# A change to a kernel

A Trainium2 kernel in Tile for eight cores. Each change is traced through the code before it is run; then its result is given, and at the end why.

## The inputs

From the reference program:

~~~python
D_MODEL = 1024
BATCH = 1
SEQ = 1024
DEPTH = 1
CHUNK = 64
MEM_TOKENS = 256
SSM_WIDTH = D_MODEL // 2
SSM_GROUP_CH = 16
SSM_GROUPS = SSM_WIDTH // SSM_GROUP_CH
SSM_STATE = 64
FOX_WIDTH = D_MODEL - SSM_WIDTH
FOX_HEAD_DIM = 64
FOX_HEADS = FOX_WIDTH // FOX_HEAD_DIM
Q_BLOCK = 128
IN_PROJ_COLS = SSM_WIDTH + 3 * FOX_WIDTH + FOX_HEADS
XA_HEADS = 4
XA_HEAD_DIM = D_MODEL // XA_HEADS
FFN_HIDDEN = int(math.ceil(8 * D_MODEL / 3 / 256) * 256)
RMS_EPS = 1e-6
NEG_INF = -1e30
DT_MIN = 1e-3
DT_MAX = 1e-1
kernel_name = "hybrid_s5_fox_memxattn_block"
~~~

The reference program's inputs, by name, type and shape, before any split over the cores:

~~~text
x: bfloat16 [1, 1024, 1024]
mem: bfloat16 [1, 256, 1024]
mix_pre_g: bfloat16 [1024]
w_in: bfloat16 [1024, 2056]
ssm_a_re: bfloat16 [32, 64]
ssm_a_im: bfloat16 [32, 64]
ssm_log_dt: bfloat16 [32]
ssm_b_re: bfloat16 [32, 64, 16]
ssm_b_im: bfloat16 [32, 64, 16]
ssm_c_re: bfloat16 [32, 16, 64]
ssm_c_im: bfloat16 [32, 16, 64]
ssm_d: bfloat16 [512]
ssm_glu_w: bfloat16 [512, 512]
ssm_glu_b: bfloat16 [512]
fox_f_bias: bfloat16 [8]
ssm_out_g: bfloat16 [512]
fox_out_g: bfloat16 [512]
w_out: bfloat16 [1024, 1024]
mix_post_g: bfloat16 [1024]
xa_pre_g: bfloat16 [1024]
mem_g: bfloat16 [1024]
xa_wq: bfloat16 [1024, 1024]
xa_wkv: bfloat16 [1024, 2048]
xa_wo: bfloat16 [1024, 1024]
xa_post_g: bfloat16 [1024]
ffn_pre_g: bfloat16 [1024]
w_gate: bfloat16 [1024, 2816]
w_up: bfloat16 [1024, 2816]
w_down: bfloat16 [2816, 1024]
ffn_post_g: bfloat16 [1024]
~~~

## The kernel

This version passes the check below. Parts that the changes do not touch are left out, as marked.

~~~python
import math
from contextlib import ExitStack
import concourse.bass as bass
import concourse.tile as tile
from concourse import mybir
BF = mybir.dt.bfloat16
FH = mybir.dt.float16
F32 = mybir.dt.float32
ALU = mybir.AluOpType
ACT = mybir.ActivationFunctionType
AX = mybir.AxisListType
P = 128
TWO_PI = 6.2831845
MAGIC = 12582912.0
EPS = 1e-6
NCORES = 8
HID = 2816
def input_shard_spec():
    eight = ("core_a", "core_b", "hbm")
    four = ("core_a", "core_b")
    return {
        "mem": (None, "hbm", None),
        "ssm_a_re": (eight, None),
        "ssm_a_im": (eight, None),
        "ssm_log_dt": (eight,),
        "ssm_b_re": (eight, None, None),
        "ssm_b_im": (eight, None, None),
        "ssm_c_re": (eight, None, None),
        "ssm_c_im": (eight, None, None),
        "ssm_d": (eight,),
        "fox_f_bias": (eight,),
        "xa_wq": (None, four),
        "xa_wo": (four, None),
    }
def bc(ap, axis, n):
    u = ap.unsqueeze(axis)
    shape = list(u.shape)
    shape[axis] = n
    return u.broadcast_to(shape)
def kernel(tc: tile.TileContext, ins: dict, outs: list) -> None:
    nc = tc.nc
    with nc.allow_non_contiguous_dma(reason="small parameter loads"):
        _body(tc, ins, outs)
def _body(tc, ins, outs):
    nc = tc.nc
    V, S, G, T, Y = nc.vector, nc.scalar, nc.gpsimd, nc.tensor, nc.sync
    out = outs[0]
    groups = [list(range(NCORES))]
    ctx = ExitStack()
    with ctx:
        per = ctx.enter_context(tc.sbuf_pool(name="per", bufs=1))
        ps = ctx.enter_context(tc.psum_pool(name="ps", bufs=1))
        def bank(shape, dt=F32, name="bk"):
            return ps.tile(shape, dt, name=name, tag="s", bufs=3)
        def mbank(shape, dt=F32, name="mb"):
            return ps.tile(shape, dt, name=name, tag="m", bufs=1)
        def wide(shape, dt=F32, name="wd"):
            return ps.tile(shape, dt, name=name, tag="w", bufs=2)
        pidS = S.partition_id()
        pidY = Y.partition_id()
        ident = per.tile([P, P], BF, name="ident")
        idh = per.tile([P, P], FH, name="idh")
        wo_all = per.tile([P, 8, 1024], BF, name="wo_all", tag="wout")
        wos = wo_all[:, 0:4]
        wof = wo_all[:, 4:8]
        glw = per.tile([64, 8, 512], BF, name="glw", tag="glw")
        mn_all = per.tile([P, 8, 2048], FH, name="mn_all", tag="mnall")
        gt = per.tile([64, 8, P], FH, name="gt")
        fx = per.tile([P, 8, 64], FH, name="fx")
        xown = per.tile([P, 1024], BF, name="xown")
        g_mpost = per.tile([P, 1024], BF, name="g_mpost")
        g_xpost = per.tile([P, 1024], BF, name="g_xpost")
        g_fpost = per.tile([P, 1024], BF, name="g_fpost")
        gains = per.tile([P, 32], F32, name="gains")
        gmem, gxa, gffn = gains[:, 0:8], gains[:, 8:16], gains[:, 16:24]
        gso, gfo = gains[:, 24:28], gains[:, 28:32]
        glb = per.tile([1, 512], BF, name="glb")
        ones = per.tile([P, P], BF, name="ones")
        mhalf = per.tile([P, 8], F32, name="mhalf")
        coll = ctx.enter_context(ExitStack())
        early_stack = ExitStack()
        ea = early_stack.enter_context(tc.sbuf_pool(name="early", bufs=1))
        xp = early_stack.enter_context(tc.sbuf_pool(name="xp", bufs=1))
        wr = ea.tile([P, 8, 4, 64], BF, name="wr", tag="rot")
        wf = ea.tile([P, 8, 1], BF, name="wf")
        gmn = ea.tile([8, P], BF, name="gmn")
        gn = ea.tile([32, P], BF, name="gn")
        par = ea.tile([64, 136], BF, name="par")
        c_b = ea.tile([64, 2, 64], BF, name="c_b")
        row = ea.tile([1, 4], BF, name="row")
        row2 = ea.tile([1, 65], BF, name="row2")
        win = ins["w_in"].rearrange("(k p) c -> p k c", p=P)
        x = ins["x"]
        xq = []
        for i in range(4):
            xq.append(xp.tile([P, 2, 1024], BF, name=f"x{i}", offset=i * 4096))
        def load_x(i):
            Y.dma_start(out=xq[i][:],
                        in_=x[0, i * 256:(i + 1) * 256, :].rearrange("(t p) c -> p t c", p=P))
        def load_w(b):
            S.dma_start(out=wr[:, :, b], in_=win[:, :, bass.ds(pidS * 64 + b * 512, 64)])
        def rstd_of(dst, ssq, n, eps):
            w = ssq.shape[1]
            tmp = per.tile([P, w], F32, name="ms", tag="ms", bufs=4)
            G.tensor_scalar(out=tmp[:], in0=ssq, scalar1=1.0 / n, scalar2=eps,
                            op0=ALU.mult, op1=ALU.add)
            G.tensor_tensor(out=dst, in0=tmp[:], in1=mhalf[:, 0:w], op=ALU.pow)
        def rstd_of2(dst, sa, sb, eps):
            tmp = per.tile([P, 1], F32, name="ms1", tag="ms", bufs=4)
            G.tensor_scalar(out=tmp[:], in0=sa, scalar1=sb, scalar2=eps,
                            op0=ALU.add, op1=ALU.add)
            G.tensor_tensor(out=dst, in0=tmp[:], in1=mhalf[:, 0:1], op=ALU.pow)
        def early(shape, dt, name, **kw):
            return ea.tile(shape, dt, name=name, **kw)
        def t2k(name):
            return ea.tile([P, 512], F32, name=name, tag="t2k", bufs=4)
        def frac_neg(dst, src, tmp):
            V.tensor_scalar(out=tmp, in0=src, scalar1=MAGIC, scalar2=None, op0=ALU.add)
            V.scalar_tensor_tensor(out=dst, in0=tmp, scalar=MAGIC, in1=src,
                                   op0=ALU.subtract, op1=ALU.subtract)
        order = ctx.enter_context(ExitStack())
        order.enter_context(tc.manual_schedule(engines={
            mybir.EngineType.PE, mybir.EngineType.Activation, mybir.EngineType.DVE,
            mybir.EngineType.Pool, mybir.EngineType.SP}))
        load_x(0)
        load_x(1)
        Y.dma_start(out=gmn[:], in_=ins["mix_pre_g"].rearrange("(k p) -> k p", p=P))
        def load_wy(b):
            Y.dma_start(out=wr[:, :, b], in_=win[:, :, bass.ds(pidY * 64 + b * 512, 64)])
        xt = [xq[i // 2][:, i % 2] for i in range(8)]
        G.memset(ident[:], 0.0)
        G.affine_select(out=ident[:], in_=ident[:], compare_op=ALU.not_equal, fill=1.0,
                        base=0, pattern=[[-1, P]], channel_multiplier=1)
        G.dma_start(out=row[:], in_=ins["ssm_log_dt"][:].unsqueeze(0))
        G.dma_start(out=par[:, 0:4], in_=ins["ssm_a_re"].rearrange("g n -> n g"))
        G.dma_start(out=par[:, 4:8], in_=ins["ssm_a_im"].rearrange("g n -> n g"))
        G.dma_start(out=par[:, 8:72].rearrange("p (g j) -> p g j", g=4),
                    in_=ins["ssm_b_re"].rearrange("g n j -> n g j"))
        G.dma_start(out=par[:, 72:136].rearrange("p (g j) -> p g j", g=4),
                    in_=ins["ssm_b_im"].rearrange("g n j -> n g j"))
        for i in (2, 3):
            G.dma_start(out=xq[i][:],
                        in_=x[0, i * 256:(i + 1) * 256, :].rearrange("(t p) c -> p t c", p=P))
        G.dma_start(out=c_b[:, 0], in_=ins["ssm_c_re"].rearrange("g i n -> (g i) n"))
        G.dma_start(out=c_b[:, 1], in_=ins["ssm_c_im"].rearrange("g i n -> (g i) n"))
        ssx = early([P, 8], F32, "ssx")
        rsx = early([P, 8], F32, "rsx")
        xT = xp.tile([P, 8, 1024], BF, name="xT", offset=16384)
        rB = early([P, 2, 512], F32, "rB")
        qa = early([69, 1024], FH, "qa")
        ka = early([69, 1024], FH, "ka")
        uT = early([P, 1024], FH, "uT")
        vN = early([P, 8, 65], FH, "vN")
        fN = early([P, 8], F32, "fN")
        idf = early([P, P], F32, "idf")
        idd = early([64, 2, 64], BF, "idd")
        sgn = early([P, 1], F32, "sgn")
        dph = early([P, 1], F32, "dph")
        dph2 = early([P, 1], F32, "dph2")
        scl = early([P, 1], F32, "scl")
        scl2 = early([P, 1], F32, "scl2")
        hpi = early([P, 1], F32, "hpi")
        o8 = early([P, 8], F32, "o8")
        kc = early([P, 8, 5], FH, "kc")
        qc = early([P, 8, 5], FH, "qc")
        V.memset(ones[:], 1.0)
        V.memset(mhalf[:], -0.5)
        V.memset(vN[:, :, 64:65], 1.0)
        V.memset(sgn[0:64], 1.0)
        V.memset(sgn[64:128], -1.0)
# ... lines 171 to 175 left out
        V.memset(qc[:, :, 2:5], 32.0)
        V.tensor_scalar(out=dph2[:], in0=dph[:], scalar1=0.25, scalar2=None, op0=ALU.add)
        V.tensor_scalar(out=scl[:], in0=sgn[:], scalar1=-TWO_PI, scalar2=None, op0=ALU.mult)
        V.tensor_scalar(out=scl2[:], in0=sgn[:], scalar1=TWO_PI, scalar2=None, op0=ALU.mult)
        V.tensor_copy(out=idh[:], in_=ident[:])
        V.tensor_copy(out=idf[:], in_=ident[:])
        V.tensor_copy(out=idd[:], in_=bc(ident[0:64, 0:64], 1, 2))
# ... lines 183 to 206 left out
        for g in range(4):
            V.tensor_copy(out=pin[64:128, g, 7], in_=ident[64:128, 64 + g * 16:80 + g * 16])
        cc = coll.enter_context(tc.collective(
            replica_groups=groups, shared_outs=[mn_all[:], gt[:], fx[:]], sems=3))
        sem_mn, sem_gt, sem_fx = cc.sems
        wAh = early([P, 8, P], FH, "wAh")
        wBh = early([P, 8, 64], FH, "wBh")
        wVh = early([P, 8, 65], FH, "wVh")
        gmix = early([P, 8], F32, "gmix")
        def square_x(tt):
            sq = per.tile([P, 1024], BF, name="sq", tag="sqj", bufs=2)
            S.activation(out=sq[:], in_=xt[tt], func=ACT.Square, accum_out=ssx[:, tt:tt + 1])
        def xpose(tt):
            tp = bank([P, 8, P], BF, "tp")
            for k in range(8):
                T.transpose(out=tp[:, k], in_=xt[tt][:, k * 128:(k + 1) * 128], identity=ident[:])
            return tp
        def xevac(tt, tp):
            V.tensor_copy(out=xT[:, :, tt * 128:(tt + 1) * 128], in_=tp[:])
        pab = [wide([P, 2, 512], F32, "pab") for _ in range(2)]
        def passA(g):
            for k in range(8):
                T.matmul(out=pab[g][:, 0], lhsT=wAh[:, k], rhs=xT[:, k, g * 512:g * 512 + 512],
                         start=k == 0, stop=k == 7)
        def passB(g):
            for k in range(8):
                T.matmul(out=pab[g][0:64, 1], lhsT=wBh[:, k], rhs=xT[:, k, g * 512:g * 512 + 512],
                         start=k == 0, stop=k == 7)
        def passV(g):
            pv = bank([P, 4, 65], F32, "pv")
            for j in range(4):
                tt = 4 * g + j
                for k in range(8):
                    T.matmul(out=pv[:, j], lhsT=xT[:, k, tt * 128:(tt + 1) * 128],
                             rhs=wVh[:, k], start=k == 0, stop=k == 7)
            return pv
        def stats_x(g):
            gs = slice(4 * g, 4 * g + 4)
            rstd_of(rsx[:, gs], ssx[:, gs], 1024, EPS)
        def rows_x(g):
            rbp = bank([P, 512], F32, "rbp")
            for j in range(4):
                T.matmul(out=rbp[:, j * 128:(j + 1) * 128], lhsT=bc(rsx[:, 4 * g + j], 1, P),
                         rhs=idf[:], start=True, stop=True)
            S.copy(out=rB[:, g], in_=rbp[:])
        def evac_u(g):
            V.tensor_tensor(out=uT[64:128, g * 512:g * 512 + 512], in0=pab[g][64:128, 0],
                            in1=rB[64:128, g], op=ALU.mult)
        def evac_q(g):
            V.tensor_tensor(out=qa[0:64, g * 512:g * 512 + 512], in0=pab[g][0:64, 0],
                            in1=rB[0:64, g], op=ALU.mult)
        def evac_k(g):
            V.tensor_tensor(out=ka[0:64, g * 512:g * 512 + 512], in0=pab[g][0:64, 1],
                            in1=rB[0:64, g], op=ALU.mult)
        def evac_f(g, pv):
            gs = slice(4 * g, 4 * g + 4)
            V.tensor_tensor(out=fN[:, gs], in0=pv[:, :, 64], in1=rsx[:, gs], op=ALU.mult)
        def evac_v(g, pv):
            gs = slice(4 * g, 4 * g + 4)
            V.tensor_tensor(out=vN[:, gs, 0:64], in0=pv[:, :, 0:64], in1=bc(rsx[:, gs], 2, 64),
                            op=ALU.mult)
        junk = early([P, 1], F32, "junk")
        def preload(func):
            S.activation(out=junk[:], in_=hpi[:], func=func)
        def warm(n):
            wp = mbank([P, 512], F32, "wp")
            for _ in range(n):
                T.matmul(out=wp[:], lhsT=ones[:], rhs=bc(ones[:], 1, 4), start=True, stop=True)
        def evac_vs(g, pv):
            for j in range(4):
                S.activation(out=vN[:, 4 * g + j, 0:64], in_=pv[:, j, 0:64], func=ACT.Copy,
                             scale=rsx[:, 4 * g + j:4 * g + j + 1])
        prm = early([P, 205], F32, "prm")
        are, aim = prm[:, 0:4], prm[:, 4:8]
# ... lines 281 to 291 left out
        NA = 4 * 9
# ... lines 293 to 312 left out
        Y.dma_start(out=row2[:, 0:64], in_=ins["ssm_d"][:].unsqueeze(0))
        Y.dma_start(out=row2[:, 64:65], in_=ins["fox_f_bias"][:].unsqueeze(0))
        load_wy(3)
        Y.dma_start(out=wf[:], in_=win[:, :, bass.ds(pidY + 2048, 1)])
# ... lines 317 to 325 left out
        Y.dma_start(out=mem[:], in_=ins["mem"][0])
        Y.dma_start(out=wq[:], in_=ins["xa_wq"].rearrange("(k p) c -> p k c", p=P))
        wkv = ins["xa_wkv"].rearrange("(k p) c -> p k c", p=P)
        Y.dma_start(out=wk[:], in_=wkv[:, :, bass.ds((pidY // 2) * 256, 256)])
        Y.dma_start(out=wv[:], in_=wkv[:, :, bass.ds((pidY // 2) * 256 + 1024, 256)])
        Y.dma_start(out=wo[:], in_=ins["xa_wo"].rearrange("(k p) c -> p k c", p=P))
        Y.dma_start(out=glb[:], in_=ins["ssm_glu_b"][:].unsqueeze(0))
        Y.dma_start(out=glw[:], in_=ins["ssm_glu_w"].rearrange("(r p) c -> p r c", p=64))
        Y.dma_start(out=wo_all[:], in_=ins["w_out"].rearrange("(k p) c -> p k c", p=P))
        Y.dma_start(out=xown[:], in_=x[0, bass.ds(pidY * 128, 128), :])
        Y.dma_start(out=g_mpost[:], in_=ins["mix_post_g"][:].partition_broadcast(P))
        Y.dma_start(out=g_xpost[:], in_=ins["xa_post_g"][:].partition_broadcast(P))
        Y.dma_start(out=g_fpost[:], in_=ins["ffn_post_g"][:].partition_broadcast(P))
        wgd = ins["w_gate"].rearrange("(k p) c -> p k c", p=P)
        HC = [(i * 512, min(512, HID - i * 512)) for i in range(6)]
        wud = ins["w_up"].rearrange("(k p) c -> p k c", p=P)
        wg0 = per.tile([P, 8, 512], BF, name="wg0")
        wu0 = per.tile([P, 8, 512], BF, name="wu0")
        wgc, wuc = [wg0], [wu0]
        Y.dma_start(out=wg0[:], in_=wgd[:, :, 0:512])
        Y.dma_start(out=wu0[:], in_=wud[:, :, 0:512])
# ... lines 347 to 352 left out
        T.matmul(out=pp[:, 0:136], lhsT=idd[:].rearrange("p h n -> p (h n)"), rhs=par[:],
                 start=True, stop=True)
        T.matmul(out=pp[:, 136:140], lhsT=ones[0:1], rhs=row[:], start=True, stop=True)
        V.tensor_copy(out=prm[:, 0:140], in_=pp[:, 0:140])
        square_x(2)
        square_x(3)
        S.activation(out=dtt[:], in_=ldt, func=ACT.Exp)
        square_x(4)
        tp4 = xpose(4)
        xevac(4, tp4)
        V.tensor_mul(out=lam[:], in0=are, in1=dtt[:])
        V.scalar_tensor_tensor(out=th[:], in0=aim, scalar=1.0 / (2 * math.pi), in1=dtt[:],
                               op0=ALU.mult, op1=ALU.mult)
        V.tensor_tensor(out=rk3, in0=bc(lam[:], 2, 9), in1=bc(kk[:], 1, 4), op=ALU.mult)
        V.tensor_scalar(out=tmp4[:], in0=th[:], scalar1=MAGIC, scalar2=None, op0=ALU.add)
        tp5 = xpose(5)
        xevac(5, tp5)
        S.activation(out=rk[:], in_=rk[:], func=ACT.Exp)
        stats_x(0)
        G.tensor_tensor(out=den[:], in0=are, in1=are, op=ALU.mult)
        G.tensor_tensor(out=w4[:], in0=aim, in1=aim, op=ALU.mult)
        G.tensor_tensor(out=den[:], in0=den[:], in1=w4[:], op=ALU.add)
        G.memset(onf[:], 1.0)
        G.memset(tri[:], 1.0)
        G.affine_select(out=tri[:], in_=tri[:], compare_op=ALU.is_ge, fill=0.0, base=0,
                        pattern=[[1, P]], channel_multiplier=-1)
        gps = mbank([P, 8], BF, "gps")
        T.transpose(out=gps[:], in_=gmn[:], identity=ident[0:8, 0:8])
        V.tensor_copy(out=gmix[:], in_=gps[:])
        V.scalar_tensor_tensor(out=thn[:], in0=tmp4[:], scalar=MAGIC, in1=th[:],
                               op0=ALU.subtract, op1=ALU.subtract)
        tp6 = xpose(6)
        xevac(6, tp6)
        V.tensor_scalar(out=ph8[:], in0=thn[:], scalar1=-8.0, scalar2=None, op0=ALU.mult)
        V.tensor_scalar(out=th[:], in0=thn[:], scalar1=-1.0, scalar2=None, op0=ALU.mult)
        tp7 = xpose(7)
        V.scalar_tensor_tensor(out=wAh[:, :, 0:64], in0=wr[:, :, 1], scalar=0.125,
                               in1=bc(gmix[:], 2, 64), op0=ALU.mult, op1=ALU.mult)
        G.tensor_tensor(out=wAh[:, :, 64:128], in0=wr[:, :, 0], in1=bc(gmix[:], 2, 64), op=ALU.mult)
        V.tensor_scalar(out=tmp4[:], in0=ph8[:], scalar1=MAGIC, scalar2=None, op0=ALU.add)
        V.tensor_tensor(out=a0, in0=bc(th[:], 2, 9), in1=bc(kk[:], 1, 4), op=ALU.mult)
        xevac(7, tp7)
        V.scalar_tensor_tensor(out=phr[:], in0=tmp4[:], scalar=MAGIC, in1=ph8[:],
                               op0=ALU.subtract, op1=ALU.subtract)
        V.tensor_scalar(out=a1, in0=a0, scalar1=dph[:, 0:1], scalar2=None, op0=ALU.add)
        V.tensor_scalar(out=a0, in0=a0, scalar1=dph2[:, 0:1], scalar2=None, op0=ALU.add)
        V.tensor_scalar(out=arg[:, 2 * NA:2 * NA + 4], in0=th[:], scalar1=0.25, scalar2=None,
                        op0=ALU.add)
        V.tensor_copy(out=arg[:, 2 * NA + 4:2 * NA + 8], in_=th[:])
        frac_neg(sc[:], arg[:], argt[:])
        square_x(5)
        G.tensor_tensor(out=rot[:, 1].rearrange("p (g c) -> p g c", g=4), in0=bc(phr[:], 2, P),
                        in1=bc(ch[:], 1, 4), op=ALU.mult)
        G.tensor_tensor(out=wVh[:, :, 0:64], in0=wr[:, :, 3], in1=bc(gmix[:], 2, 64), op=ALU.mult)
        G.tensor_tensor(out=wVh[:, :, 64:65], in0=wf[:], in1=bc(gmix[:], 2, 1), op=ALU.mult)
        rows_x(0)
        passA(0)
        S.activation(out=sc[:], in_=sc[:], func=ACT.Sin, scale=-TWO_PI)
        rtm = t2k("rtm")
        rfr = t2k("rfr")
        rab = t2k("rab")
        V.tensor_scalar(out=rtm[:], in0=rot[:, 1], scalar1=MAGIC, scalar2=None, op0=ALU.add)
        V.scalar_tensor_tensor(out=rfr[:], in0=rtm[:], scalar=MAGIC, in1=rot[:, 1],
                               op0=ALU.subtract, op1=ALU.subtract)
        passA(1)
        square_x(6)
        square_x(7)
        S.activation(out=rab[:], in_=rfr[:], func=ACT.Abs)
        S.activation(out=rot[:, 1], in_=rfr[:], func=ACT.Sin, scale=scl2[:, 0:1])
        S.activation(out=rot[:, 0], in_=rab[:], func=ACT.Sin, scale=-TWO_PI, bias=hpi[:, 0:1])
        G.tensor_copy(out=cdup[:], in_=bc(c_b[:], 2, 2))
        G.memset(mq[:], 0.0)
        G.affine_select(out=mq[:], in_=mq[:], compare_op=ALU.is_ge, fill=-1e30, base=0,
                        pattern=[[-1, P]], channel_multiplier=1)
        G.memset(mk[:], 0.0)
        G.affine_select(out=mk[:], in_=mk[:], compare_op=ALU.is_ge, fill=-1e30, base=0,
                        pattern=[[1, P]], channel_multiplier=-1)
# ... lines 430 to 432 left out
        def us_sel(hf):
            cs = slice(64 * hf, 64 * hf + 64)
            for g in range(4):
                pf = pin[64:128, g].rearrange("p b j -> p (b j)")
                for k in range(8):
                    T.matmul(out=us_ps[:, g, cs], lhsT=pf[:, (7 - k) * 16:(7 - k) * 16 + 128],
                             rhs=u8[:, 7 - k, cs], start=k == 0, stop=k == 7)
        t1 = early([P, 4, 9], F32, "t1")
        t2 = early([P, 4, 9], F32, "t2")
# ... lines 442 to 446 left out
        V.reciprocal(out=den[:], in_=den[:])
        V.tensor_mul(out=abr[:], in0=rk3[:, :, 1], in1=sc[:, 2 * NA:2 * NA + 4])
        V.tensor_mul(out=abi[:], in0=rk3[:, :, 1], in1=sc[:, 2 * NA + 4:2 * NA + 8])
        V.tensor_scalar(out=den[:], in0=den[:], scalar1=sgn[:, 0:1], scalar2=None, op0=ALU.mult)
        V.tensor_scalar(out=abr[:], in0=abr[:], scalar1=-1.0, scalar2=None, op0=ALU.add)
        V.tensor_mul(out=u4[:], in0=abi[:], in1=aim)
        V.tensor_mul(out=fim[:], in0=abi[:], in1=are)
        V.tensor_mul(out=fre[:], in0=abr[:], in1=are)
        V.tensor_mul(out=v4[:], in0=abr[:], in1=aim)
        V.tensor_mul(out=t2[:], in0=rk3, in1=sc[:, NA:2 * NA].rearrange("p (g k) -> p g k", g=4))
        V.tensor_add(out=fre[:], in0=fre[:], in1=u4[:])
        V.tensor_sub(out=fim[:], in0=fim[:], in1=v4[:])
        V.tensor_mul(out=t1[:], in0=rk3, in1=sc[:, 0:NA].rearrange("p (g k) -> p g k", g=4))
        V.tensor_mul(out=fre[:], in0=fre[:], in1=den[:])
        V.tensor_mul(out=fim[:], in0=fim[:], in1=den[:])
# ... lines 462 to 465 left out
        V.tensor_tensor(out=bbi[:], in0=bc(fre[:], 2, 16), in1=bim, op=ALU.mult)
        V.tensor_tensor(out=w64[:], in0=bc(fim[:], 2, 16), in1=bre, op=ALU.mult)
        V.tensor_tensor(out=bbr[:], in0=bc(fre[:], 2, 16), in1=bre, op=ALU.mult)
        V.tensor_tensor(out=u64[:], in0=bc(fim[:], 2, 16), in1=bim, op=ALU.mult)
        V.tensor_add(out=bbi[:], in0=bbi[:], in1=w64[:])
        V.tensor_sub(out=bbr[:], in0=bbr[:], in1=u64[:])
# ... lines 472 to 478 left out
        T.transpose(out=cps[:, 128:160], in_=gn[:], identity=ident[0:32, 0:32])
        rows_x(1)
        S.copy(out=cT[:].rearrange("p r n -> p (r n)"), in_=cps[:, 0:128])
        S.copy(out=gains[:], in_=cps[:, 128:160])
# ... lines 483 to 488 left out
        G.tensor_tensor(out=hu4, in0=bc(bbi[:], 2, 8), in1=bc(t2[:, :, 0:8], 3, 16), op=ALU.mult)
        V.tensor_tensor(out=hh4, in0=bc(bbr[:], 2, 8), in1=bc(t1[:, :, 0:8], 3, 16), op=ALU.mult)
        V.tensor_sub(out=hb[:].rearrange("p g c -> p (g c)"), in0=hh[:], in1=hu[:])
        cre = bc(cT[:, 0].rearrange("p (g i) -> p g i", g=4), 2, 9)
        cim = bc(cT[:, 1].rearrange("p (g i) -> p g i", g=4), 2, 9)
        ga = early([P, 4, 9, 16], F32, "ga")
        gb = early([P, 4, 9, 16], F32, "gb")
        gc = early([P, 4, 9, 16], F32, "gc")
        gd = early([P, 4, 9, 16], F32, "gd", tag="wAh")
        dec = early([P, 4, P], F32, "dec")
        G.tensor_copy(out=dec[:], in_=bc(rk3[:, :, 8], 2, P))
        G.memset(dec[:, :, 0:1], 0.0)
        G.tensor_tensor(out=gb[:], in0=cim, in1=bc(t2[:], 3, 16), op=ALU.mult)
        G.tensor_tensor(out=wBh[:], in0=wr[:, :, 2], in1=bc(gmix[:], 2, 64), op=ALU.mult)
        V.tensor_copy(out=ex[:, :, 7], in_=hb[:, :, 0:16])
        evac_u(1)
        evac_f(0, pv0)
        evac_vs(0, pv0)
        V.tensor_tensor(out=ga[:], in0=cre, in1=bc(t1[:], 3, 16), op=ALU.mult)
        hps = mbank([P, 4, P], BF, "hps")
        for g in range(4):
            T.transpose(out=hps[:, g], in_=hb[:, g], identity=ident[:])
        bm = early([P, 4, 192], BF, "bm")
        V.tensor_copy(out=bm[:, :, 0:128], in_=hps[:])
        S.copy(out=bm[:, :, 128:192], in_=hps[:, :, 0:64])
        us_sel(1)
        us = early([P, 4, P], FH, "us")
        S.copy(out=us[:], in_=us_ps[:])
        pd = mbank([P, 65], F32, "pd")
        T.matmul(out=pd[:], lhsT=ones[0:1], rhs=row2[:], start=True, stop=True)
# ... lines 519 to 522 left out
        G.tensor_tensor(out=dg[:].rearrange("p g (t i) -> p g t i", t=8), in0=bc(adiag[:], 1, 4),
                        in1=bc(d_b.rearrange("p (g i) -> p g i", g=4), 2, 8), op=ALU.mult)
        V.tensor_sub(out=gp[:, :, 7:16], in0=ga[:], in1=gb[:])
        evac_q(0)
        G.tensor_tensor(out=gc[:, :, 1:9], in0=cre[:, :, 1:9], in1=bc(t2[:, :, 1:9], 3, 16), op=ALU.mult)
        G.tensor_tensor(out=gd[:, :, 1:9], in0=cim[:, :, 1:9], in1=bc(t1[:, :, 1:9], 3, 16), op=ALU.mult)
        G.tensor_tensor(out=gc[:, :, 1:9], in0=gc[:, :, 1:9], in1=gd[:, :, 1:9], op=ALU.add)
        G.tensor_scalar(out=cm2[:], in0=gc[:, :, 1:9], scalar1=scl[:, 0:1],
                        scalar2=1.0 / TWO_PI, op0=ALU.mult, op1=ALU.mult)
# ... lines 532 to 544 left out
        sq = per.tile([P, 1024], BF, name="sq", tag="sqj", bufs=2)
        S.activation(out=sq[:], in_=mem[:], func=ACT.Square, accum_out=ssm_[:])
        rstd_of(rsm[:], ssm_[:], 1024, EPS)
        preload(ACT.Softplus)
        z0 = t2k("z0")
        z1 = t2k("z1")
        zz = t2k("zz")
        nc0 = early([P, 8], F32, "nc0")
        V.tensor_tensor(out=z0[:], in0=w0[:], in1=rot[:, 0], op=ALU.mult)
        V.tensor_tensor(out=z1[:], in0=w1[:], in1=rot[:, 1], op=ALU.mult)
        evac_f(1, pv1)
        evac_q(1)
        lf = early([P, 8], F32, "lf")
        li = early([P, 8], F32, "li")
        S.activation(out=lf[:], in_=fN[:], func=ACT.Softplus, scale=-1.0, bias=nfb[:, 0:1])
        evac_vs(1, pv1)
        preload(ACT.Gelu_apprx_tanh)
        memT = xp.tile([P, 8, P], FH, name="memT", offset=4096)
# ... lines 563 to 565 left out
        for k in range(8):
            S.activation(out=memT[:, k], in_=mtp[:, k], func=ACT.Copy, scale=gmem[:, k:k + 1])
        passB(0)
        V.tensor_add(out=z0[:], in0=z0[:], in1=z1[:])
        V.tensor_tensor_scan(out=li[:], data0=o8[:], data1=lf[:], initial=0.0, op0=ALU.mult,
                             op1=ALU.add)
        V.tensor_sub(out=li[:], in0=li[:], in1=lf[:])
        cps2 = bank([P, 8], F32, "cps2")
        T.matmul(out=cps2[:], lhsT=tri[:], rhs=lf[:], start=True, stop=False)
        T.matmul(out=cps2[:], lhsT=onf[:], rhs=li[:], start=False, stop=True)
        V.tensor_tensor_scan(out=zz[:], data0=dec[:].rearrange("p g c -> p (g c)"), data1=z0[:],
                             initial=0.0, op0=ALU.mult, op1=ALU.add)
        zc = early([P, 4, P], BF, "zc")
        zs = early([P, 4, P], BF, "zs")
# ... lines 580 to 598 left out
        fsend = xp.tile([P, 8, 64], FH, name="fsend", offset=30720)
# ... lines 600 to 602 left out
        def smax(qt):
# ... lines 604 to 606 left out
            elif qt == 1:
                sm = sm0[0][:, 128:512]
            else:
                sm = bank([P, 512], F32, "sm")
                sm0.append(sm)
# ... lines 612 to 620 left out
        def qrows_v(hf):
            hs = slice(4 * hf, 4 * hf + 4)
            V.tensor_scalar(out=qc[:, hs, 0], in0=mx[:, hs], scalar1=-1.0 / 32, scalar2=None, op0=ALU.mult)
            V.scalar_tensor_tensor(out=qc[:, hs, 1], in0=mx[:, hs], scalar=-1.0 / 32, in1=qc[:, hs, 0],
                                   op0=ALU.mult, op1=ALU.subtract)
        def qrows(hf):
            qp = bank([P, 512], F32, "qp")
            for j in range(4):
                T.matmul(out=qp[64:69, j * 128:(j + 1) * 128], lhsT=qc[:, 4 * hf + j],
                         rhs=idh[:], start=True, stop=True)
            S.copy(out=qa[64:69, hf * 512:hf * 512 + 512], in_=qp[64:69])
        def scores(hf, kt):
            q0 = max(kt * 128, hf * 512)
            n = hf * 512 + 512 - q0
            diag = kt * 128 >= hf * 512
            st = bank([P, 512], F32, "st")
            T.matmul(out=st[:, 0:n], lhsT=ka[:, kt * 128:(kt + 1) * 128],
                     rhs=qa[:, q0:q0 + n], start=True, stop=not diag)
            if diag:
                T.matmul(out=st[:, 0:128], lhsT=ident[:], rhs=mk[:], start=False, stop=True)
            pt = xp.tile([P, 512], FH, name=f"pt{hf}_{kt}", offset=16384 + 1024 * (4 * hf + kt))
            S.activation(out=pt[:, 512 - n:512], in_=st[:, 0:n], func=ACT.Exp)
            pts[hf, kt] = pt
        def values(hf):
            hs = slice(4 * hf, 4 * hf + 4)
            ov = bank([P, 4, 65], F32, "ov")
            for j in range(4):
                qt = 4 * hf + j
                for kt in range(qt + 1):
                    T.matmul(out=ov[:, j], lhsT=pts[hf, kt][:, j * 128:(j + 1) * 128],
                             rhs=vN[:, kt], start=kt == 0, stop=kt == qt)
            V.reciprocal(out=rs8[:, hs], in_=ov[:, :, 64])
            V.tensor_tensor(out=fsend[:, hs], in0=ov[:, :, 0:64], in1=bc(rs8[:, hs], 2, 64),
                            op=ALU.mult)
        wqT = xp.tile([P, 2, 1024], FH, name="wqT", offset=0)
        def wq_t(dt):
            wtp = mbank([P, 8, P], BF, "wtp")
            for k in range(8):
                T.transpose(out=wtp[:, k], in_=wq[:, k, dt * 128:(dt + 1) * 128], identity=ident[:])
            S.copy(out=wqT[:, dt].rearrange("p (k q) -> p k q", k=8), in_=wtp[:])
        gT = xp.tile([64, 1024], FH, name="gT", offset=28672)
        g8 = gT[:].rearrange("p (c t) -> p t c", t=8)
        def unselect(hf):
            go = bank([P, 4, P], F32, "go")
            for t in range(4 * hf, 4 * hf + 4):
                pf = pot[:, t].rearrange("p b i -> p (b i)")
                for g in range(4):
                    T.matmul(out=go[0:64, t - 4 * hf], lhsT=pf[:, (3 - g) * 16:(3 - g) * 16 + 64],
                             rhs=ygl[:, g], start=g == 0, stop=g == 3)
            V.tensor_copy(out=g8[:, 4 * hf:4 * hf + 4], in_=go[0:64])
        kvT = xp.tile([P, 4, P], FH, name="kvT", offset=6144)
        mn = xp.tile([P, 2048], FH, name="mn", offset=8192)
        def m_half(hf, ring):
            mp = ring([P, 4, P], F32, "mp")
            for j in range(4):
                k = 4 * hf + j
                for dt in range(2):
                    T.matmul(out=mp[:, j], lhsT=wqT[:, dt, k * 128:(k + 1) * 128],
                             rhs=kvT[:, dt], start=dt == 0, stop=dt == 1)
            V.tensor_tensor(out=mn[:, hf * 512:hf * 512 + 512].rearrange("p (j m) -> p j m", j=4),
                            in0=mp[:], in1=gB[:, hf], op=ALU.mult)
        def n_half(hf):
            np_ = bank([P, 512], F32, "np_")
            for dt in range(2):
                T.matmul(out=np_[:], lhsT=kvT[:, 2 + dt], rhs=wo[:, dt, hf * 512:hf * 512 + 512],
                         start=dt == 0, stop=dt == 1)
            V.tensor_scalar(out=mn[:, 1024 + hf * 512:1536 + hf * 512], in0=np_[:],
                            scalar1=rsm[:, 0:1], scalar2=None, op0=ALU.mult)
# ... lines 689 to 696 left out
        def toeplitz(g):
            exf = ex[:, g].rearrange("p b j -> p (b j)")
            gpf = gp[:, g].rearrange("p b i -> p (b i)")
            T.matmul(out=tz[:, g], lhsT=ident[:], rhs=dg[:, g], start=True, stop=False)
            for k in range(8):
                T.matmul(out=tz[:, g], lhsT=exf[:, (7 - k) * 16:(7 - k) * 16 + 128],
                         rhs=gpf[:, k * 16:k * 16 + 128], start=False, stop=k == 7)
        toeplitz(0)
        toeplitz(1)
        qrows_v(0)
        smax(6)
        smax(7)
        qrows_v(1)
        toeplitz(2)
        toeplitz(3)
        tzs = early([P, 4, P], BF, "tzs")
        S.copy(out=tzs[:], in_=tz[:])
        qrows(0)
        wq_t(1)
        kvp = mbank([P, 4, P], F32, "kvp")
        def kv_mm(i, w):
            for dt in range(2):
                for k in range(8):
                    T.matmul(out=kvp[:, 2 * i + dt], lhsT=w[:, k, dt * 128:(dt + 1) * 128],
                             rhs=memT[:, k], start=k == 0, stop=k == 7)
        kv_mm(0, wk)
        qrows(1)
        yps = bank([P, 4, P], F32, "yps")
        for g in range(4):
            T.matmul(out=yps[:, g], lhsT=tzs[:, g], rhs=us[:, g], start=True, stop=False)
            T.matmul(out=yps[:, g, 1:128], lhsT=gp[:, g, 8:16].rearrange("p b i -> p (b i)"),
                     rhs=zc[:, g, 0:127], start=False, stop=False)
            T.matmul(out=yps[:, g, 1:128], lhsT=cm2[:, g].rearrange("p b i -> p (b i)"),
                     rhs=zs[:, g, 0:127], start=False, stop=True)
        ygl = early([P, 4, P], FH, "ygl")
        S.activation(out=ygl[:], in_=yps[:], func=ACT.Gelu_apprx_tanh)
        preload(ACT.Exp)
        kv_mm(1, wv)
        V.tensor_copy(out=kvT[:], in_=kvp[:])
        scores(0, 0)
        scores(0, 1)
        unselect(0)
        scores(0, 2)
        scores(0, 3)
        scores(1, 0)
        unselect(1)
        cc.remote_dma_broadcast_einops(gt[:], gT[:], remote_sem=sem_gt,
                                       rearrange="R p (S t) -> S p R t")
        scores(1, 1)
        rbm = mbank([P, P], F32, "rbm")
        T.matmul(out=rbm[:], lhsT=bc(rsm[:, 0], 1, P), rhs=idf[:], start=True, stop=True)
        gB = early([P, 2, 4, P], F32, "gB", tag="rot")
        V.tensor_tensor(out=gB[:].rearrange("p a b m -> p (a b) m"), in0=bc(rbm[:], 1, 8),
                        in1=bc(gxa, 2, P), op=ALU.mult)
        scores(1, 2)
        values(0)
        scores(1, 3)
        m_half(0, mbank)
        scores(1, 4)
        scores(1, 5)
        scores(1, 6)
        m_half(1, mbank)
        scores(1, 7)
        values(1)
        cc.remote_dma_broadcast_einops(fx[:], fsend[:], remote_sem=sem_fx,
                                       rearrange="R p S c -> S p R c")
        n_half(0)
        n_half(1)
        cc.remote_dma_broadcast_einops(mn_all[:], mn[:], remote_sem=sem_mn, repeat="R p c -> S p R c")
        cc.wait_inc(sem_gt, 16, acquire=[gt[:]])
        glpw = wide([P, 2, 512], F32, "glpw")
        glp, gnp = glpw[:, 0], glpw[:, 1]
        def glu_mm(lo, hi):
            for r in range(lo, hi):
                T.matmul(out=glp, lhsT=gt[:, r], rhs=glw[:, r], start=False, stop=r == 7)
        T.matmul(out=glp, lhsT=ones[0:1], rhs=glb[:], start=True, stop=False)
        glu_mm(0, 8)
        for r in range(8):
            T.matmul(out=gnp[:, r * 64:(r + 1) * 64], lhsT=gt[:, r], rhs=idh[0:64, 0:64],
                     start=True, stop=True)
        cc.wait_inc(sem_fx, 16, acquire=[fx[:]])
        cc.wait_inc(sem_mn, 16, acquire=[mn_all[:]])
        coll.close()
        early_stack.close()
        ph = ctx.enter_context(tc.sbuf_pool(name="ph", bufs=1, reuse_waits="tile"))
        la = ctx.enter_context(tc.sbuf_pool(name="late", bufs=1, reuse_waits="tile"))
        off = 0
        loads = {}
        for i, (c0, cn) in list(enumerate(HC))[1:]:
            for lst, src, nm in ((wgc, wgd, "wg"), (wuc, wud, "wu")):
                t = la.tile([P, 8, cn], BF, name=f"{nm}{i}", offset=off)
                off += 16 * cn
                if len(lst) == 1 and nm == "wg":
                    G.memset(t[:, 0, 0:1], 0.0)
                loads[nm, i] = (t, src[:, :, c0:c0 + cn])
                lst.append(t)
        wdd = ins["w_down"].rearrange("(k p) c -> p k c", p=P)
        def load_gu(i):
            for nm in ("wg", "wu"):
                t, src = loads[nm, i]
                Y.dma_start(out=t[:], in_=src)
        def wd(kt):
            if kt < 8:
                return wd0[:, kt]
            return wd1[:, kt - 8] if kt < 12 else wd2[:, kt - 12]
        load_gu(1)
        st2 = ph.tile([P, 2], F32, name="st2")
        rr2 = ph.tile([P, 2], F32, name="rr2")
        sg = ph.tile([P, 512], BF, name="sg")
        S.activation(out=sg[:], in_=glp, func=ACT.Tanh, scale=0.5)
        ys = ph.tile([P, 512], FH, name="ys")
        V.scalar_tensor_tensor(out=ys[:], in0=sg[:], scalar=1.0, in1=gnp, op0=ALU.add, op1=ALU.mult)
        ytp = bank([P, 4, P], FH, "ytp")
        for k in range(4):
            T.transpose(out=ytp[:, k], in_=ys[:, k * 128:(k + 1) * 128], identity=idh[:])
        ysT = ph.tile([P, 4, P], FH, name="ysT")
        V.tensor_tensor(out=ysT[:], in0=ytp[:], in1=bc(gso, 2, P), op=ALU.mult)
        sq = per.tile([P, 1024], BF, name="sq", tag="sqj", bufs=2)
        S.activation(out=sq[:, 0:512], in_=ys[:], func=ACT.Square, accum_out=st2[:, 0:1])
        rstd_of(rr2[:, 0:1], st2[:, 0:1], 512, 4 * EPS)
        pA = [wide([P, 512], F32, "pA") for _ in range(2)]
        for hf in range(2):
            for k in range(4):
                T.matmul(out=pA[hf][:], lhsT=ysT[:, k],
                         rhs=wos[:, k, hf * 512:hf * 512 + 512], start=k == 0, stop=k == 3)
        zA = ph.tile([P, 1024], F32, name="zA")
        fxf = fx[:].rearrange("p r c -> p (r c)")
        ftp = mbank([P, 4, P], FH, "ftp")
        for k in range(4):
            T.transpose(out=ftp[:, k], in_=fxf[:, k * 128:(k + 1) * 128], identity=idh[:])
        fT = ph.tile([P, 4, P], FH, name="fT")
        V.tensor_tensor(out=fT[:], in0=ftp[:], in1=bc(gfo, 2, P), op=ALU.mult)
        sq = per.tile([P, 1024], BF, name="sq", tag="sqj", bufs=2)
        S.activation(out=sq[:, 0:512], in_=fxf, func=ACT.Square, accum_out=st2[:, 1:2])
        rstd_of(rr2[:, 1:2], st2[:, 1:2], 512, EPS)
        for hf in range(2):
            S.activation(out=zA[:, hf * 512:hf * 512 + 512], in_=pA[hf][:],
                         func=ACT.Copy, scale=rr2[:, 0:1])
        pB = [bank([P, 512], F32, "pB") for _ in range(2)]
        for hf in range(2):
            for k in range(4):
                T.matmul(out=pB[hf][:], lhsT=fT[:, k],
                         rhs=wof[:, k, hf * 512:hf * 512 + 512], start=k == 0, stop=k == 3)
        warm(16)
        wd0 = per.tile([P, 8, 1024], BF, name="wd0", tag="wout")
        wd1 = per.tile([P, 4, 1024], BF, name="wd1", tag="glw")
        wd2 = per.tile([P, 10, 1024], BF, name="wd2", tag="mnall")
        Y.dma_start(out=wd0[:, 0:4], in_=wdd[:, 0:4])
        load_gu(2)
        Y.dma_start(out=wd0[:, 4:8], in_=wdd[:, 4:8])
        load_gu(3)
        Y.dma_start(out=wd1[:], in_=wdd[:, 8:12])
        load_gu(4)
        load_gu(5)
        Y.dma_start(out=wd2[:, 0:4], in_=wdd[:, 12:16])
        Y.dma_start(out=wd2[:, 4:10], in_=wdd[:, 16:22])
        rst = ph.tile([P, 8], F32, name="rst")
        ss = ph.tile([P, 16], F32, name="ss")
        sidx = [0]
        def postnorm(zsrc, res, gpost, name, out_dt=FH):
            i = sidx[0]
            sidx[0] += 1
            zg = ph.tile([P, 1024], F32, name="zg", tag="zg", bufs=1)
            for hf in range(2):
                sl = slice(hf * 512, hf * 512 + 512)
                z = zsrc(hf)
                sq = per.tile([P, 1024], BF, name="sq", tag="sqj", bufs=2)
                S.activation(out=sq[:, 0:512], in_=z, func=ACT.Square, scale=1.0 / 32,
                             accum_out=ss[:, 2 * i + hf:2 * i + hf + 1])
                V.tensor_tensor(out=zg[:, sl], in0=z, in1=gpost[:, sl], op=ALU.mult)
            rstd_of2(rst[:, i:i + 1], ss[:, 2 * i:2 * i + 1], ss[:, 2 * i + 1:2 * i + 2], EPS)
            xn = ph.tile([P, 1024], out_dt, name=name, tag=name)
            for hf in range(2):
                sl = slice(hf * 512, hf * 512 + 512)
                V.scalar_tensor_tensor(out=xn[:, sl], in0=zg[:, sl], scalar=rst[:, i:i + 1],
                                       in1=res[:, sl], op0=ALU.mult, op1=ALU.add)
            return xn
        def z1(hf):
            sl = slice(hf * 512, hf * 512 + 512)
            V.scalar_tensor_tensor(out=zA[:, sl], in0=pB[hf][:], scalar=rr2[:, 1:2], in1=zA[:, sl],
                                   op0=ALU.mult, op1=ALU.add)
            return zA[:, sl]
        x1 = postnorm(z1, xown, g_mpost, "x1")
        def pre_transpose(xn, gain, name):
            i = sidx[0]
            sidx[0] += 1
            hT = ph.tile([P, 8, P], FH, name=name, tag="hT", bufs=1)
            for hf in range(2):
                sl = slice(hf * 512, hf * 512 + 512)
                tp = bank([P, 4, P], FH, "tph")
                for j in range(4):
                    T.transpose(out=tp[:, j], in_=xn[:, hf * 512 + j * 128:hf * 512 + (j + 1) * 128],
                                identity=idh[:])
                if gain is None:
                    V.tensor_copy(out=hT[:, 4 * hf:4 * hf + 4], in_=tp[:])
                else:
                    V.tensor_tensor(out=hT[:, 4 * hf:4 * hf + 4], in0=tp[:],
                                    in1=bc(gain[:, 4 * hf:4 * hf + 4], 2, P), op=ALU.mult)
                sq = per.tile([P, 1024], BF, name="sq", tag="sqj", bufs=2)
                S.activation(out=sq[:, 0:512], in_=xn[:, sl], func=ACT.Square, scale=1.0 / 32,
                             accum_out=ss[:, 2 * i + hf:2 * i + hf + 1])
            rstd_of2(rst[:, i:i + 1], ss[:, 2 * i:2 * i + 1], ss[:, 2 * i + 1:2 * i + 2], EPS)
            return hT, rst[:, i:i + 1]
        h2T, rs_h2 = pre_transpose(x1, None, "h2T")
        scp = ph.tile([P, 1], F32, name="scp")
        V.tensor_scalar(out=scp[:], in0=rs_h2, scalar1=1.0 / 16.0, scalar2=None, op0=ALU.mult)
        scn = ph.tile([P, 1], F32, name="scn")
        V.tensor_scalar(out=scn[:], in0=rs_h2, scalar1=-1.0 / 16.0, scalar2=None, op0=ALU.mult)
        sx = [wide([P, 512], F32, "sx") for _ in range(2)]
        mv = mn_all[:, :, 0:1024].rearrange("p r (k m) -> p k r m", k=8)
        mxa = ph.tile([P, 4], F32, name="mxa")
        bia = ph.tile([P, 4], F32, name="bia")
        sma = ph.tile([P, 4], F32, name="sma")
        rca = ph.tile([P, 4], F32, name="rca")
        pa_ = ph.tile([P, 1024], FH, name="pa_")
        pxT = ph.tile([P, 8, P], FH, name="pxT")
        ox = [bank([P, 512], F32, "ox") for _ in range(2)]
        for hf in range(2):
            for k in range(8):
                T.matmul(out=sx[hf][:].rearrange("p (r m) -> p r m", r=4),
                         lhsT=h2T[:, k], rhs=mv[:, k, 4 * hf:4 * hf + 4], start=k == 0, stop=k == 7)
        def xmax(hf):
            hs = slice(2 * hf, 2 * hf + 2)
            V.reduce_max(out=mxa[:, hs], in_=sx[hf][:].rearrange("p (h m) -> p h m", h=2), axis=AX.X)
            V.tensor_scalar(out=bia[:, hs], in0=mxa[:, hs], scalar1=scn[:, 0:1], scalar2=None,
                            op0=ALU.mult)
            for h in (2 * hf, 2 * hf + 1):
                S.activation(out=pa_[:, h * 256:(h + 1) * 256],
                             in_=sx[hf][:, (h % 2) * 256:(h % 2) * 256 + 256],
                             func=ACT.Exp, scale=scp[:, 0:1], bias=bia[:, h:h + 1],
                             accum_out=sma[:, h:h + 1])
        def xscale(h):
            V.reciprocal(out=rca[:, h:h + 1], in_=sma[:, h:h + 1])
            V.tensor_scalar(out=pa_[:, h * 256:(h + 1) * 256], in0=pa_[:, h * 256:(h + 1) * 256],
                            scalar1=rca[:, h:h + 1], scalar2=None, op0=ALU.mult)
        def xout(hf):
            ptp = mbank([P, 4, P], FH, "ptp")
            for j in range(4):
                T.transpose(out=ptp[:, j], in_=pa_[:, hf * 512 + j * 128:hf * 512 + (j + 1) * 128],
                            identity=idh[:])
            V.tensor_copy(out=pxT[:, 4 * hf:4 * hf + 4], in_=ptp[:])
            for oh in range(2):
                for r in range(4 * hf, 4 * hf + 4):
                    T.matmul(out=ox[oh][:], lhsT=pxT[:, r],
                             rhs=mn_all[:, r, 1024 + oh * 512:1536 + oh * 512],
                             start=r == 0, stop=r == 7)
        xmax(0)
        xscale(0)
        xscale(1)
        xmax(1)
        xout(0)
        xscale(2)
        xscale(3)
        xout(1)
        warm(13)
        def z2(hf):
            return ox[hf][:]
        x2 = postnorm(z2, x1, g_xpost, "x2")
        h3T, rs_h3 = pre_transpose(x2, gffn, "h3T")
        S.activation(out=scp[:], in_=scn[:], func=ACT.Silu)
        dn = [wide([P, 512], F32, "dn") for _ in range(2)]
        prev = None
        def down(i, c0, cn, hidT):
            for j in range(cn // 128):
                kt = c0 // 128 + j
                for hf in range(2):
                    T.matmul(out=dn[hf][:], lhsT=hidT[:, j],
                             rhs=wd(kt)[:, hf * 512:hf * 512 + 512], start=kt == 0, stop=kt == 21)
        for i, (c0, cn) in enumerate(HC):
            gp_ = bank([P, 512], F32, "gp_")
            for k in range(8):
                T.matmul(out=gp_[:, 0:cn], lhsT=h3T[:, k], rhs=wgc[i][:, k],
                         start=k == 0, stop=k == 7)
            up_ = bank([P, 512], F32, "up_")
            for k in range(8):
                T.matmul(out=up_[:, 0:cn], lhsT=h3T[:, k], rhs=wuc[i][:, k],
                         start=k == 0, stop=k == 7)
            sl_ = ph.tile([P, 512], BF, name="sl_", tag="sl_", bufs=2)
            S.activation(out=sl_[:, 0:cn], in_=gp_[:, 0:cn], func=ACT.Silu, scale=rs_h3)
            hid = ph.tile([P, 512], BF, name="hid", tag="hid", bufs=2)
            V.scalar_tensor_tensor(out=hid[:, 0:cn], in0=up_[:, 0:cn], scalar=rs_h3,
                                   in1=sl_[:, 0:cn], op0=ALU.mult, op1=ALU.mult)
            if prev is not None:
                down(*prev)
            htp = bank([P, 4, P], BF, "htp")
            for j in range(cn // 128):
                T.transpose(out=htp[:, j], in_=hid[:, j * 128:(j + 1) * 128], identity=ident[:])
            hidT = ph.tile([P, 4, P], BF, name="hidT", tag="hidT", bufs=2)
            V.tensor_copy(out=hidT[:, 0:cn // 128], in_=htp[:, 0:cn // 128])
            prev = (i, c0, cn, hidT)
        down(*prev)
        def z3(hf):
            return dn[hf][:]
        x3 = postnorm(z3, x2, g_fpost, "x3", BF)
        order.close()
        ga = la.tile([P, 8, 1024], BF, name="ga_out", offset=0)
        with tc.collective(replica_groups=groups, shared_outs=[ga[:]], sems=1) as c2:
            (s2,) = c2.sems
            c2.remote_dma_broadcast_einops(ga[:], x3[:], remote_sem=s2, repeat="R p c -> S p R c")
            c2.wait_inc(s2, 16, acquire=[ga[:]])
        for r in range(8):
            eng = Y if r % 2 == 0 else S
            eng.dma_start(out=out[0, r * 128:(r + 1) * 128, :], in_=ga[:, r])
~~~

## The check

Each version is built for the chip and then run in the instruction-level simulator with its race detector on. The run must end, and the outputs must be finite and agree with the reference within bounds. A version can fail by a data race, a semaphore race, a deadlock, NaN or inf, wrong values, a read of memory that it has not written, or a refusal by the build. The simulator fills memory that was never written with NaN and refuses most reads of bytes that still belong to an earlier tile. Tile gives a tile its slot at its first write; tiles of one tag take their slots in the order in which the code first writes them, while other ready work may be reordered; a deadlock over slots is found when the kernel is built. The race detector takes semaphore waits and drains, with what follows from them, as order. Queue order serves between TensorE's matmuls and transposes, except in the row-tile case below; on another engine it does not order a compute instruction's write after an earlier compute instruction's read, whatever the distance. It also counts as data races, when nothing orders them, two engines on one PSUM bank and 32-partition quadrant, reads included; two matmuls from different row tiles of one tiling mode into one bank and quadrant; and two Pool instructions in which different Q7 cores both read or both write the same 16 partitions, the cores being counted from each operand's start partition. A wait on an engine's compute instruction covers its earlier compute instructions. Most reads of SBUF or PSUM bytes last written under another tensor's name are refused, padding included.

## Change 1, to the kernel above

~~~diff
--- before.py
+++ after.py
@@ -2,6 +2,8 @@
 from contextlib import ExitStack
 import concourse.bass as bass
 import concourse.tile as tile
+from concourse.libnrt import (PhysicalAddress, get_dma_mask_from_physical,
+                              logical_to_physical_core_id)
 from concourse import mybir
 BF = mybir.dt.bfloat16
 FH = mybir.dt.float16
@@ -865,27 +867,26 @@
                              accum_out=ss[:, 2 * i + hf:2 * i + hf + 1])
                 V.tensor_tensor(out=zg[:, sl], in0=z, in1=gpost[:, sl], op=ALU.mult)
             rstd_of2(rst[:, i:i + 1], ss[:, 2 * i:2 * i + 1], ss[:, 2 * i + 1:2 * i + 2], EPS)
-            xn = ph.tile([P, 1024], out_dt, name=name, tag=name)
+            xn = [ph.tile([P, 512], out_dt, name=f"{name}_{hf}") for hf in range(2)]
             for hf in range(2):
                 sl = slice(hf * 512, hf * 512 + 512)
-                V.scalar_tensor_tensor(out=xn[:, sl], in0=zg[:, sl], scalar=rst[:, i:i + 1],
-                                       in1=res[:, sl], op0=ALU.mult, op1=ALU.add)
+                V.scalar_tensor_tensor(out=xn[hf][:], in0=zg[:, sl], scalar=rst[:, i:i + 1],
+                                       in1=res(hf), op0=ALU.mult, op1=ALU.add)
             return xn
         def z1(hf):
             sl = slice(hf * 512, hf * 512 + 512)
             V.scalar_tensor_tensor(out=zA[:, sl], in0=pB[hf][:], scalar=rr2[:, 1:2], in1=zA[:, sl],
                                    op0=ALU.mult, op1=ALU.add)
             return zA[:, sl]
-        x1 = postnorm(z1, xown, g_mpost, "x1")
+        x1 = postnorm(z1, lambda hf: xown[:, hf * 512:hf * 512 + 512], g_mpost, "x1")
         def pre_transpose(xn, gain, name):
             i = sidx[0]
             sidx[0] += 1
             hT = ph.tile([P, 8, P], FH, name=name, tag="hT", bufs=1)
             for hf in range(2):
-                sl = slice(hf * 512, hf * 512 + 512)
                 tp = bank([P, 4, P], FH, "tph")
                 for j in range(4):
-                    T.transpose(out=tp[:, j], in_=xn[:, hf * 512 + j * 128:hf * 512 + (j + 1) * 128],
+                    T.transpose(out=tp[:, j], in_=xn[hf][:, j * 128:(j + 1) * 128],
                                 identity=idh[:])
                 if gain is None:
                     V.tensor_copy(out=hT[:, 4 * hf:4 * hf + 4], in_=tp[:])
@@ -893,7 +894,7 @@
                     V.tensor_tensor(out=hT[:, 4 * hf:4 * hf + 4], in0=tp[:],
                                     in1=bc(gain[:, 4 * hf:4 * hf + 4], 2, P), op=ALU.mult)
                 sq = per.tile([P, 1024], BF, name="sq", tag="sqj", bufs=2)
-                S.activation(out=sq[:, 0:512], in_=xn[:, sl], func=ACT.Square, scale=1.0 / 32,
+                S.activation(out=sq[:, 0:512], in_=xn[hf][:], func=ACT.Square, scale=1.0 / 32,
                              accum_out=ss[:, 2 * i + hf:2 * i + hf + 1])
             rstd_of2(rst[:, i:i + 1], ss[:, 2 * i:2 * i + 1], ss[:, 2 * i + 1:2 * i + 2], EPS)
             return hT, rst[:, i:i + 1]
@@ -951,7 +952,7 @@
         warm(13)
         def z2(hf):
             return ox[hf][:]
-        x2 = postnorm(z2, x1, g_xpost, "x2")
+        x2 = postnorm(z2, lambda hf: x1[hf][:], g_xpost, "x2")
         h3T, rs_h3 = pre_transpose(x2, gffn, "h3T")
         S.activation(out=scp[:], in_=scn[:], func=ACT.Silu)
         dn = [wide([P, 512], F32, "dn") for _ in range(2)]
@@ -987,13 +988,33 @@
         down(*prev)
         def z3(hf):
             return dn[hf][:]
-        x3 = postnorm(z3, x2, g_fpost, "x3", BF)
+        x3h = postnorm(z3, lambda hf: x2[hf][:], g_fpost, "x3", BF)
         order.close()
-        ga = la.tile([P, 8, 1024], BF, name="ga_out", offset=0)
-        with tc.collective(replica_groups=groups, shared_outs=[ga[:]], sems=1) as c2:
-            (s2,) = c2.sems
-            c2.remote_dma_broadcast_einops(ga[:], x3[:], remote_sem=s2, repeat="R p c -> S p R c")
-            c2.wait_inc(s2, 16, acquire=[ga[:]])
-        for r in range(8):
-            eng = Y if r % 2 == 0 else S
-            eng.dma_start(out=out[0, r * 128:(r + 1) * 128, :], in_=ga[:, r])
+        ga = la.tile([P, 2, 8, 512], BF, name="ga_out", offset=0)
+        with tc.collective(replica_groups=groups, shared_outs=[ga[:]], sems=4) as c2:
+            for arm in tc.SwitchCoreId([mybir.EngineType.Pool], n=512):
+                r = arm.logical % NCORES
+                root = logical_to_physical_core_id(arm.logical - r, arm.node_id_4, trn_type="TRN2")
+                pa = PhysicalAddress.from_phys(root, node_id=arm.node_id_4)
+                if r == 0:
+                    c2.wait_entry_barrier(synchronizes=[ga[:]])
+                    for hf in range(2):
+                        got = [0, 0]
+                        for other in range(1, NCORES):
+                            src = logical_to_physical_core_id(arm.logical + other, arm.node_id_4,
+                                                              trn_type="TRN2")
+                            mask = get_dma_mask_from_physical(src, root)
+                            got[other // 4] += mask.bit_count()
+                        c2.wait_inc(c2.sems[2 * hf], got[0], acquire=[ga[:, hf, 0:4]])
+                        c2.wait_inc(c2.sems[2 * hf + 1], got[1], acquire=[ga[:, hf, 4:8]])
+                else:
+                    for hf in range(2):
+                        c2.remote_dma(ga[:, hf, r], x3h[hf][:], remote_sem=c2.sems[2 * hf + r // 4],
+                                      pid=pa.pnc, routing_id=pa.rid,
+                                      dma_engine_mask=get_dma_mask_from_physical(arm.pa.phys, root))
+        for hf in range(2):
+            cs = slice(hf * 512, hf * 512 + 512)
+            rows = out[0, :, cs].rearrange("(r p) c -> p r c", p=P)
+            S.dma_start(out=rows[:, 0], in_=x3h[hf][:])
+            Y.dma_start(out=rows[:, 1:4], in_=ga[:, hf, 1:4])
+            S.dma_start(out=rows[:, 4:8], in_=ga[:, hf, 4:8])
~~~

### Trace

1. The diff, hunk by hunk.
- Imports: three names for physical core ids and DMA masks.
- `postnorm`: `xn` becomes two `[P, 512]` tiles `{name}_0` and `{name}_1` in `ph`; `res` becomes a function of `hf`.
- The call for `x1` passes a lambda over `xown`.
- `pre_transpose`: the transposes and `Square` read `xn[hf]`; the local `sl` goes.
- The call for `x2` passes a lambda over `x1`; the call for `x3h` passes one over `x2`.
- The end: `ga` becomes `[P, 2, 8, 512]` BF; four semaphores replace one; the broadcast becomes `remote_dma` from cores 1 to 7 to core 0, inside `tc.SwitchCoreId` on Pool; the waits stand only in the arm `r == 0`; six output DMAs replace eight.

2. Tiles of `postnorm`. For `x1`, FH, each half holds 512 x 2 = 1024 bytes per partition, and two halves equal the former 2048. Could both halves fall on one tag with one slot, so that `x1_1` waits for the release of `x1_0`? The helper `early` returns `ea.tile(shape, dt, name=name, **kw)` with no tag in a `bufs=1` pool, and its tiles `t1` and `t2` live together, so the given name separates slots there. `x1_0` and `x1_1` are different names. No slot cycle follows.

3. Values of `postnorm`. For `hf=0`, `xn[0]` takes `zg[:, 0:512]`, `rst[:, i:i+1]` and `xown[:, 0:512]`; for `hf=1`, the columns 512 to 1023. Each operand is `[P, 512]` in SBUF with a `[P, 1]` scalar, legal on VectorE. Is a loop variable captured late? The lambdas take `hf` as their argument, and the lambda `x1[hf][:]` is called only after `x1` is bound. For `x2` the residual is `x1[0]`, `x1[1]`; for `x3h` it is `x2[0]`, `x2[1]`. Each was written in full by the earlier call.

4. `pre_transpose`. The first trip, `hf=0, j=0`, reads `xn[0][:, 0:128]`; the last, `hf=1, j=3`, reads `xn[1][:, 384:512]`, formerly columns 896 to 1023. `Square` reads 512 columns of the same half. The dropped `sl` has no remaining user, since the gain is sliced by `4 * hf`. PSUM tags and banks are as before, so the engine pairs on each bank do not change.

5. Place of `ga`. Its size is 2 x 8 x 512 x 2 = 16384 bytes at offset 0 of `la`, the same as before. In `la`, `wg1` takes 16 x 512 = 8192 bytes from 0 and `wu1` 8192 from 8192. So `ga_out` covers exactly `wg1` and `wu1`, both filled by `load_gu(1)` on every core. Their last readers are the matmuls for `i=1` in the FFN loop. Until something writes these bytes as `ga_out`, they belong to `wg1` and `wu1`.

6. Semaphores. Root waits: for `hf=0`, `other` 1 to 3 add to `got[0]` and 4 to 7 to `got[1]`, waited on `sems[0]` and `sems[1]`; `hf=1` uses `sems[2]` and `sems[3]`. Sender `r=1`, `hf=0` increments `sems[0]`; `r=5`, `hf=1` increments `sems[3]`; `r=7`, `hf=1` the same. The count is `mask.bit_count()` of `get_dma_mask_from_physical(src, root)`, and the sender passes the mask of `(arm.pa.phys, root)`, the same pair. The former wait was 16 for eight senders, two per sender; if the masks have two bits the new counts are 6 and 8. Can different increments meet one wait? Each semaphore has one wait, for the sum of all its senders, so a partial arrival cannot pass it.

7. Entry to the root's buffer. Could a sender write while core 0 still reads `wg1`? The root arm calls `c2.wait_entry_barrier(synchronizes=[ga[:]])`. The sender arm prints no such call; whether `remote_dma` itself waits at the barrier is inside the builder, as it was for the broadcast. No printed line decides it.

8. Destinations on core 0. The sender writes `ga[:, hf, r]`, `[P, 512]`, from `x3h[hf]`, `[P, 512]`, both BF. After all seven senders, slots 1 to 7 of both halves hold data on core 0 and slot 0 does not. Is slot 0 read? The output DMAs read `ga[:, hf, 1:4]` and `ga[:, hf, 4:8]`, and row 0 comes from `x3h[hf]`. On core 0, every byte read has a writer, and the waits acquire `0:4` and `4:8`, which cover the reads. Rows 0, 1 to 3 and 4 to 7 in two column halves cover all of `out`.

9. The same output lines on core 3. They stand after the `with` and outside `SwitchCoreId`, with no test on the core, so each core runs them. On core 3 the arm takes the `else` branch: it sends `x3h[0]` and `x3h[1]` to `root`, with `pid=pa.pnc`. Who writes `ga_out` on core 3? Every `remote_dma` has the root's `pid`; the removed broadcast had written all eight slots on every core, and the removed `c2.wait_inc(s2, 16, acquire=[ga[:]])` ran on every core. No remaining line writes `ga` there, and no acquire runs there.

10. Followed to the read. On core 3, `Y.dma_start(out=rows[:, 1:4], in_=ga[:, 0, 1:4])` reads bytes 1024 to 4095 of the region. The last writer of these bytes on that core is the DMA into `wg1` (bytes 0 to 8191). `ga[:, 1, 4:8]` reads bytes 12288 to 16383, last written as `wu1`. The check refuses most reads of bytes last written under another tensor's name. Cores 1 to 7 all do this, on every schedule.

11. Beyond the read, the contents would also be wrong: core 3 stores its own rows 384 to 511 of the result into rows 0 to 127 of its `out`, and weights into the others. Whether those seven outputs are compared does not alter the refused read.

12. Weighing. The split of `xn`, the semaphore counts and the root's reads come out right. The unguarded output DMAs on cores 1 to 7 read `ga_out` bytes that still hold `wg1` and `wu1`; that is certain wherever those cores are simulated, and comes before any comparison of values. The forecast is a refused read of another tile's bytes, with some doubt left in case only core 0's end counts.

Verdict before the run: it reads memory that it has not written, or goes out of bounds (chance of passing: 30 in 100).

### Result

The version read memory that it had not written, or went out of bounds.

~~~text
concourse.bass_interp.WorkerFailure: Worker process crashed during simulation: 3 (exit code 1), 7 (exit code 1)
Worker 3 raised RuntimeError: Attempt to read data for sbuf tensor ga_out_1651 (id: 244) accessed memory that's potentially conflicting with
- wg1_1158 (line 789, id: 166)
(The other workers' errors are in this exception's `raised`, and on stderr.)
~~~

## Trying a fix

Steps 9 and 10 found it: worker 3 reads `ga_out` where `wg1` was loaded, because only core 0 receives slots but every core runs the output DMAs. A repair can confine those DMAs to `r == 0`. That arm exists on Pool only, so they go on Pool's queue, each half after its waits.

~~~diff
--- before.py
+++ after.py
@@ -1008,4 +1008,9 @@
                         c2.wait_inc(c2.sems[2 * hf], got[0], acquire=[ga[:, hf, 0:4]])
                         c2.wait_inc(c2.sems[2 * hf + 1], got[1], acquire=[ga[:, hf, 4:8]])
+                        cs = slice(hf * 512, hf * 512 + 512)
+                        rows = out[0, :, cs].rearrange("(r p) c -> p r c", p=P)
+                        G.dma_start(out=rows[:, 0], in_=x3h[hf][:])
+                        G.dma_start(out=rows[:, 1:4], in_=ga[:, hf, 1:4])
+                        G.dma_start(out=rows[:, 4:8], in_=ga[:, hf, 4:8])
                 else:
                     for hf in range(2):
@@ -1013,8 +1018,2 @@
                                       pid=pa.pnc, routing_id=pa.rid,
                                       dma_engine_mask=get_dma_mask_from_physical(arm.pa.phys, root))
-        for hf in range(2):
-            cs = slice(hf * 512, hf * 512 + 512)
-            rows = out[0, :, cs].rearrange("(r p) c -> p r c", p=P)
-            S.dma_start(out=rows[:, 0], in_=x3h[hf][:])
-            Y.dma_start(out=rows[:, 1:4], in_=ga[:, hf, 1:4])
-            S.dma_start(out=rows[:, 4:8], in_=ga[:, hf, 4:8])
~~~

No core but the root now reads `ga`, and each root read lies inside a range acquired by that arm's own count. The two halves still cover every row of `out`. Three risks remain: cores 1 to 7 leave `out` unwritten, which fails if the check compares them; the arm may not take ordinary DMAs; and the counts from `mask.bit_count()` have not been proved by a run. The first weighs most. Chance of passing: 66 in 100.

The patched version passed the check.

The pass confirms that confining the six output DMAs to the arm `r == 0` cures the fault for the check; nothing was run on a chip. The root's counts and barrier held in the simulator. Cores 1 to 7 now store nothing to `out`, and the check accepts that. The patch gives up the change's split of the output DMAs over the queues of `S` and `Y`: all six now stand on Pool's queue.

## Why change 1 failed

The rule comes from the check: most reads of bytes last written under another tensor's name are refused. It applies on each core by itself, so what core 0 receives under `ga_out` gives the other seven nothing to read. In the kernel before the change the broadcast filled all eight slots on every core, so output DMAs without a core test were in order there.

On a chip. Only the checker objects to this; by the code and the pages no harm to the result on a chip follows (not run).

The trace in hindsight. The forecast was right, and steps 8 and 10 decided it, with step 9's finding that core 3 has no writer. Step 9 is false in one phrase, "no acquire runs there", given as a reason beside the missing writer: `c2.wait_inc` executes nothing in its arm, and a dependent after the join waits for the largest count over the arms, so core 3's reads do wait; they lack a writer, not a wait. Step 6 left the mask width as an "if", and step 7 left the senders' entry barrier open; the failing run settled neither, but the patched version passed with those lines unchanged. Step 11's doubt, whether the seven other outputs are compared, is answered by that pass, in which cores 1 to 7 store nothing to `out`.

To carry over. When a broadcast to all cores becomes a send to one core, check every later read of the receive buffer that still runs on all cores, and name who writes those bytes there under that tensor's name.
